# A change to a kernel

A Trainium2 kernel in Tile. Each change is traced through the code before it is run; then its result is given, and at the end why.

## The inputs

From the reference program:

~~~python
D_MODEL = 1024
BATCH = 1
SEQ = 1024
DEPTH = 1
N_HEADS = 8
N_KV_HEADS = 2
HEAD_DIM = 64
ATTN_WIDTH = N_HEADS * HEAD_DIM
KV_WIDTH = N_KV_HEADS * HEAD_DIM
WINDOW = 128
ATTN_BLOCK = 128
CONV_CH = 512
CONV_WIDTH = 31
Q_END = ATTN_WIDTH
K_END = Q_END + KV_WIDTH
V_END = K_END + KV_WIDTH
CONV_END = V_END + 2 * CONV_CH
IN_WIDTH = CONV_END + 2 * D_MODEL
N_EXPERTS = 32
TOP_K = 4
D_EXPERT = D_MODEL
SWIGLU_ALPHA = 1.702
SWIGLU_LIMIT = 7.0
MOE_BLOCK = 128
LN_EPS = 1e-5
DEEPNORM_ALPHA = (2 * DEPTH) ** 0.25
DEEPNORM_BETA = (8 * DEPTH) ** -0.25
kernel_name = "hybrid_swa_sink_conformer_moe_deepnorm"
_drawn_inputs = setup_inputs
def setup_inputs(seed: int = 0) -> dict:
    key = jax.random.key(seed)
    ks = jax.random.split(key, 24)
    def nrm(k, shape, scale):
        return jax.random.normal(k, shape, jnp.float32) * scale
    x = nrm(ks[0], (BATCH, SEQ, D_MODEL), 1.0)
    col_scale = jnp.ones((IN_WIDTH,), jnp.float32).at[K_END:V_END].set(DEEPNORM_BETA)
    w_in = nrm(ks[1], (DEPTH, D_MODEL, IN_WIDTH), D_MODEL ** -0.5) * col_scale
    b_in = nrm(ks[2], (DEPTH, IN_WIDTH), 0.02)
    attn_sinks = nrm(ks[3], (DEPTH, N_HEADS), 0.5)
    w_attn_br = nrm(ks[4], (DEPTH, ATTN_WIDTH, D_MODEL), ATTN_WIDTH ** -0.5 * DEEPNORM_BETA)
    conv_w = nrm(ks[5], (DEPTH, CONV_WIDTH, CONV_CH), CONV_WIDTH ** -0.5)
    conv_b = nrm(ks[6], (DEPTH, CONV_CH), 0.02)
    conv_ln_g = 1.0 + nrm(ks[7], (DEPTH, CONV_CH), 0.02)
    conv_ln_b = nrm(ks[8], (DEPTH, CONV_CH), 0.02)
    w_conv_br = nrm(ks[9], (DEPTH, CONV_CH, D_MODEL), CONV_CH ** -0.5 * DEEPNORM_BETA)
    b_conv_br = nrm(ks[10], (DEPTH, D_MODEL), 0.02)
    w_o = nrm(ks[11], (DEPTH, D_MODEL, D_MODEL), D_MODEL ** -0.5 * DEEPNORM_BETA)
    ln1_g = 1.0 + nrm(ks[12], (DEPTH, D_MODEL), 0.02)
    ln1_b = nrm(ks[13], (DEPTH, D_MODEL), 0.02)
    w_router = nrm(ks[14], (DEPTH, D_MODEL, N_EXPERTS), D_MODEL ** -0.5)
    b_router = nrm(ks[15], (DEPTH, N_EXPERTS), 0.01)
    w_up = nrm(ks[16], (DEPTH, N_EXPERTS, D_MODEL, 2 * D_EXPERT), D_MODEL ** -0.5)
    b_up = nrm(ks[17], (DEPTH, N_EXPERTS, 2 * D_EXPERT), 0.02)
    w_down = nrm(ks[18], (DEPTH, N_EXPERTS, D_EXPERT, D_MODEL), D_EXPERT ** -0.5 * DEEPNORM_BETA)
    b_down = nrm(ks[19], (DEPTH, N_EXPERTS, D_MODEL), 0.02)
    ln2_g = 1.0 + nrm(ks[20], (DEPTH, D_MODEL), 0.02)
    ln2_b = nrm(ks[21], (DEPTH, D_MODEL), 0.02)
    return {"x": x, "w_in": w_in, "b_in": b_in, "attn_sinks": attn_sinks, "w_attn_br": w_attn_br,
            "conv_w": conv_w, "conv_b": conv_b, "conv_ln_g": conv_ln_g, "conv_ln_b": conv_ln_b,
            "w_conv_br": w_conv_br, "b_conv_br": b_conv_br, "w_o": w_o, "ln1_g": ln1_g, "ln1_b": ln1_b,
            "w_router": w_router, "b_router": b_router, "w_up": w_up, "b_up": b_up,
            "w_down": w_down, "b_down": b_down, "ln2_g": ln2_g, "ln2_b": ln2_b}
def setup_inputs(seed=0):
    import zlib
    import numpy as np
    out = dict(_drawn_inputs(seed))
    spreads = {}
    factors = {'b_in': 5.049,
     'attn_sinks': 8.0,
     'conv_b': 5.464,
     'conv_ln_g': 7.29,
     'conv_ln_b': 8.0,
     'b_conv_br': 3.73,
     'b_router': 4.316,
     'b_up': 8.0,
     'b_down': 6.532,
     'ln2_g': 2.951,
     'ln2_b': 2.749}
    for name, (base, spread) in spreads.items():
        noise = np.random.default_rng([zlib.crc32(name.encode()), seed]).standard_normal(out[name].shape)
        drawn = base * np.exp(spread * noise) if base else spread * noise
        out[name] = jnp.asarray(drawn.astype(out[name].dtype))
    for name, factor in factors.items():
        out[name] = (out[name] * factor).astype(out[name].dtype)
    return out
~~~

## The kernel

This version passes the check below. Parts that the changes do not touch are left out, as marked.

~~~python
import math
from contextlib import ExitStack
import concourse.bass as bass
import concourse.tile as tile
from concourse import mybir
from concourse.masks import make_identity
from concourse._compat import with_exitstack
F32 = mybir.dt.float32
F32R = mybir.dt.float32r
BF16 = mybir.dt.bfloat16
I32 = mybir.dt.int32
U32 = mybir.dt.uint32
# ... lines 13 to 15 left out
PSUM = bass.MemoryType.PSUM
DRAM = bass.MemoryType.DRAM
P = 128
S = 1024
D = 1024
NB = 8
KC = 8
NE = 32
TOPK = 4
# ... lines 25 to 39 left out
NORD = 7
MID = 16
T_AT, RT, LOG, SEL = (18, 22), 2, 6, 9
TQ = 9
TA, TB, TC, TD, TE = 0, 2, 3, 7, 2
AHEAD = 6
BROW, BC, ACTB, XG = 2, 3, 3, 3
# ... lines 47 to 56 stand in the diff
                              ln1_b, w_router, b_router, w_up, b_up, w_down, b_down, ln2_g, ln2_b, out):
    nc = tc.nc
    x, w_in, b_in = x[0], w_in[0], b_in
    w_attn_br, w_conv_br, w_o = w_attn_br[0], w_conv_br[0], w_o[0]
    conv_w, w_router = conv_w[0], w_router[0]
    w_up, b_up, w_down, b_down = w_up[0], b_up[0], w_down[0], b_down[0]
    out = out[0]
    const = ctx.enter_context(tc.tile_pool(name="const", bufs=1))
    dram = ctx.enter_context(tc.tile_pool(name="dram", bufs=1, space=DRAM))
    ident = const.tile([P, P], F32, name="ident")
    make_identity(nc, ident)
    eps_t = const.tile([P, 1], F32, name="eps_t")
    nc.vector.memset(eps_t, EPS)
    hd = dram.tile([S + 3 * P, D], F32, name="hd")
    yd = dram.tile([S + 3 * P, D], F32, name="yd")
    bud = {w: dram.tile([NE, 2 * D], F32, name=f"bud{w}") for w in (P, 32)}
    xti = dram.tile([P, 2], I32, name="xti")
    tab = dram.tile([NE * TR, 2], F32, name="tab")
    def split(hi, lo, src):
        nc.scalar.activation(hi, src, AF.Copy)
        nc.vector.tensor_tensor(lo, src, hi.bitcast(F32), op=ALU.subtract)
# ... lines 78 to 81 left out
    def acc(name):
        return ps.tile([P, 512], F32, name=name, tag="acc", bufs=5)
    def trp(name):
        return ps.tile([P, 512], F32, name=name, tag="tr", bufs=3)
    class Expert:
        def __init__(self, pfx, cap, ev, idx, fast=True):
            self.pfx, self.cap, self.ev = pfx, cap, ev
            self.m, self.gi, self.si = idx
            full, rest = divmod(cap, P)
            self.full = full
            self.blocks = [(P, i * P) for i in range(full)]
            c = full * P
            for w in (64, 32):
                if rest & w:
# ... lines 96 to 101 stand in the diff
            self.xg, self.x = {}, {}
            self.act = {}
            self.aT = {}
            self.ys = {}
            self.brow = {}
        def t(self, tag, name, shape, dt=F32, bufs=2):
            return mo.tile(list(shape), dt, name=f"{self.pfx}{name}", tag=tag, bufs=bufs)
        def fetch(self, row=None):
            if row is None:
                row = self.ev(nc.gpsimd) * TR
            for i, (w, c) in enumerate(self.blocks):
                for g in range(P // w):
                    nc.gpsimd.dma_start(self.m[g * w:(g + 1) * w, i, :], tab[bass.ds(row + c, w), :])
        def indices(self):
            r = slice(0, self.nb)
            nc.vector.tensor_copy(self.gi[:, r], self.m[:, r, 0])
            for i, (w, c) in enumerate(self.blocks):
                if w < P:
                    nc.vector.tensor_scalar(self.si[:, i:i + 1], self.m[:, i, 0:1], float(P // w),
                                            (g32 if w == 32 else g64), op0=ALU.mult, op1=ALU.add)
        def gather(self, i):
            w = self.blocks[i][0]
            xg = self.xg[i] = self.t("xg", f"xg{i}", [P, D], bufs=XG)
            nc.gpsimd.indirect_dma_start(out=xg[:w, :], out_offset=None, in_=hd[:, :],
                                         in_offset=bass.IndirectOffsetOnAxis(ap=self.gi[:w, i:i + 1], axis=0))
        def x_T(self, i):
            w = self.blocks[i][0]
            if w == P and self.split:
                self.x[i] = tuple(self.t(f"x{a}{w}", f"x{a}{i}", [P, KC, w], F32R) for a in "hl")
# ... lines 131 to 133 left out
            for k0 in range(0, KC, n):
                t = trp(f"{self.pfx}xt{i}{k0}")
                for k in range(n):
                    nc.tensor.transpose(t[:, k * w:(k + 1) * w], self.xg[i][:w, (k0 + k) * P:(k0 + k + 1) * P],
                                        ident[:w, :w])
# ... lines 139 to 141 left out
                else:
                    nc.scalar.activation(self.x[i][0][:, k0:k0 + n, :], tv, AF.Copy)
        def load(self, s):
            ev = self.ev()
            self.raw[s], self.held[s] = [], []
            for h in range(2):
                raw = self.wslot(s, f"w{s}{h}")
                if s < 8:
                    v, k = s // 4, 2 * (s % 4) + h
                    src = w_up[bass.ds(ev, 1), k * P:(k + 1) * P, v * S:(v + 1) * S]
                else:
                    src = w_down[bass.ds(ev, 1), (s - 8) * 256:(s - 7) * 256, :].rearrange(
                        "e (p j) n -> p (e j) n", j=2)[:, h, :]
                nc.sync.dma_start(raw, src)
                self.raw[s].append(raw)
        def wslot(self, s, name, dt=F32):
            early = [j for j in wfree if (j in wraw) == (name[0] == "w")]
            i = early[0] if early else wfree[0]
            wfree.remove(i)
            wraw.discard(i)
            self.held[s].append(i)
            return mo.tile([P, D], dt, name=f"{self.pfx}{name}", tag=f"W{i}", bufs=1)
        def split_w(self, s, h):
            if self.split:
# ... lines 166 to 168 left out
                if not self.keep:
                    wraw.add(self.held[s][0])
                    wfree.append(self.held[s].pop(0))
                self.hi.setdefault(s, []).append(hi)
                self.lo.setdefault(s, []).append(lo)
        def load_row(self, u):
            if any(w == P for w, c in self.blocks):
                row = self.brow[u] = self.t("brow", f"br{u}", [1, 512], bufs=BROW)
                nc.gpsimd.dma_start(row, bud[P][bass.ds(self.ev(nc.gpsimd), 1), u * 512:(u + 1) * 512])
        def load_bias(self, v):
            for i, (w, c) in enumerate(self.blocks):
                if w < P:
                    ng = P // w
                    bg = self.bias[v, i] = self.t(f"bg{w}", f"bg{i}{v}", [P, 8 * w])
                    src = bud[P if w == 64 else 32][bass.ds(self.ev(nc.gpsimd), 1), v * S:(v + 1) * S].rearrange(
                        "e (g n) -> e g n", g=ng)
                    for g in range(ng):
                        nc.gpsimd.dma_start(bg[g * w:(g + 1) * w], src[:, g].to_broadcast([w, 8 * w]))
        def bias_of(self, u):
            if u in self.brow:
                bc = self.t("bc", f"bc{u}", [P, 512], bufs=BC)
                nc.gpsimd.partition_broadcast(bc, self.brow.pop(u))
                for i, (w, c) in enumerate(self.blocks):
                    if w == P:
                        self.bias[u // 2, i, u % 2] = bc
        def mm(self, s, before=None, between=None):
            if s < 8 and s % 4 == 0 or s == 8:
                self.acc = [[acc(f"{self.pfx}{'d' if s == 8 else 'u'}{s}{i}{h}") for h in range(2 if w == P else 1)]
                            for i, (w, c) in enumerate(self.blocks)]
            raw, hi, lo = self.raw.pop(s), self.hi.pop(s, None), self.lo.pop(s, None)
            order = list(range(self.nb))[::-1 if s % 2 else 1]
            for n, i in enumerate(order):
                w, c = self.blocks[i]
                if between and n and s % 2 == 0 and w < P and self.blocks[order[n - 1]][0] == P:
                    between()
                    between = None
                if before:
# ... lines 206 to 212 stand in the diff
                        terms = [(lhs[0], hi[kk]), (lhs[0], lo[kk]), (lhs[1], hi[kk])]
# ... lines 214 to 220 stand in the diff
                    else:
                        for j, (a, b) in enumerate(terms):
                            for g in range(ng):
                                if s < 8 and w == 32:
                                    rhs = b.rearrange("p (a f b t) -> p a b f t", a=2, b=2, t=2)[:, g // 2, g % 2]
                                else:
                                    rhs = b[:, g * 8 * w:(g + 1) * 8 * w]
                                nc.tensor.matmul(self.acc[i][0][g * w:(g + 1) * w, :8 * w], a[:, k, :], rhs,
                                                 start=st and j == 0, stop=sp and j == len(terms) - 1)
            wfree.extend(self.held.pop(s))
            return between
        def swiglu(self, v, i, h=0):
            w = self.blocks[i][0]
# ... lines 234 to 237 left out
            nc.vector.tensor_tensor(tt, self.acc[i][h][:, :n], self.bias[(v, i, h) if w == P else (v, i)], op=ALU.add)
            sg = self.t("sg", f"sg{v}{i}{h}", [P, n // 2])
            nc.scalar.activation(sg, tt[:, 0::2], AF.Sigmoid, scale=SWA)
# ... lines 241 to 245 left out
        def swiglus(self, v):
            for i, (w, c) in reversed(list(enumerate(self.blocks))):
                for h in range(2 if w == P else 1):
                    self.swiglu(v, i, h)
        def act_T(self, v, i):
            w = self.blocks[i][0]
            if v == 0:
                if w == P and self.split:
                    self.aT[i] = tuple(self.t(f"a{a}{w}", f"a{a}{i}", [P, KC, w], F32R) for a in "hl")
                else:
                    self.aT[i] = (self.t(f"ah{w}", f"ar{i}", [P, KC, w]),)
            t = trp(f"{self.pfx}aT{i}{v}")
            nq = w // 32
            k0 = 4 * v
            av = self.act[v, i].rearrange("p (g f j) -> p g j f", f=P, j=min(w // 32, 2))
            for q in range(nq):
                nc.tensor.transpose(t[:, q * P:(q + 1) * P], av[:, q // 2, q % 2, :] if w == P else av[:, 0, q, :],
                                    ident)
# ... lines 264 to 266 left out
            else:
                tv = t[:, :nq * P].rearrange("p (k t) -> p k t", t=w)
                dst = [a[:, k0:k0 + 4, :] for a in self.aT[i]]
            if len(dst) == 2:
                split(dst[0], dst[1], tv)
            else:
                nc.scalar.activation(dst[0], tv, AF.Copy)
# ... lines 274 to 280 stand in the diff
        def scatter(self):
            for i, (w, c) in enumerate(self.blocks):
                ix = self.gi[:, i:i + 1]
                if w < P or i:
                    ix = self.si[:, i:i + 1]
                if w == P and i:
                    nc.gpsimd.tensor_copy(ix, self.gi[:, i:i + 1])
                s = nc.gpsimd.indirect_dma_start(out=yd.rearrange("t (c d) -> (t c) d", c=P // w),
                                                 out_offset=bass.IndirectOffsetOnAxis(ap=ix, axis=0),
                                                 in_=self.ys.pop(i), in_offset=None, compute_op=ALU.add)
                if self.full > 1 and w == P:
                    tc.declare_no_dep(s.ins, group=f"add{self.pfx}", reason="a token has one slot of an expert")
                    tc.add_to_no_dep_group(f"add{self.pfx}", s.ins)
    with ExitStack() as dctx:
        dn = dctx.enter_context(tc.tile_pool(name="dn", bufs=1))
        wctx = ExitStack()
        wp = wctx.enter_context(tc.tile_pool(name="wp", bufs=2))
        ps = dctx.enter_context(tc.tile_pool(name="ps", bufs=1, space=PSUM))
        dctx.enter_context(tc.manual_schedule())
        def slot(tag, name, dt=F32, shape=(P, S)):
            return dn.tile(list(shape), dt, name=name, tag=tag)
        def mmps(name):
            return ps.tile([P, 512], F32, name=name, tag="mm", bufs=3)
        def tmp(name, shape=(P, S)):
            return wp.tile(list(shape), F32, name=name, tag="tmp", bufs=4)
# ... lines 306 to 330 left out
        def in_cols(*cols):
            n = P // len(cols)
            return [((slice(None), slice(None), slice(i * n, (i + 1) * n)),
                     w_in[:, c0:c0 + n].rearrange("(k p) n -> p k n", p=P)) for i, c0 in enumerate(cols)]
        U = []
        xin = []
        def load_x(b):
            t = slot(f"O{b}", f"xin{b}")
            nc.sync.dma_start(t, x[b * P:(b + 1) * P, :])
            xin.append(t)
        QM = dn.tile([P, KC, S], F32, name="qkv", tag="QM")
# ... lines 342 to 356 left out
        def post_q(c):
            def post(h, sl, t):
                nc.scalar.activation(Q[c][:, sl], t, AF.Identity, bias=bq[:, c:c + 1])
            return post
        def post_k(h, sl, t):
            nc.scalar.activation(KT[:, sl], t, AF.Identity, bias=bin_c(4))
        vf = []
        def post_v(h, sl, t):
            if h == 0:
                vf.append(tmp("v"))
            nc.scalar.activation(vf[0][:, sl], t, AF.Identity, bias=bin_c(5))
        A, SG = [], {}
        def post_ug(c):
            def post(h, sl, t):
                if h == 0:
                    SG[c] = tmp(f"sg{c}")
                nc.scalar.activation(SG[c][:, sl], t, AF.Sigmoid, bias=bin_c(10 + c))
# ... lines 374 to 379 left out
        GT, M, GB = {}, [], {}
        def post_ga(c):
            def post(h, sl, t):
                if h == 0:
                    GT[c] = tmp(f"gt{c}")
                nc.scalar.activation(GT[c][:, sl], t, AF.Sigmoid, bias=bin_c(14 + c))
            return post
        def post_ya(c):
            def post(h, sl, t):
                if not M:
                    M.append(dn.tile([P, KC, S], F32, name="merged", tag="QM"))
                nc.vector.tensor_tensor(M[0][:, c, sl], t, GT[c][:, sl], op=ALU.mult)
            return post
        def post_gb(c):
            def post(h, sl, t):
                if h == 0:
                    GB[c] = slot(f"O{c}", f"gb{c}")
                nc.scalar.activation(GB[c][:, sl], t, AF.Sigmoid, bias=bin_c(22 + c))
# ... lines 398 to 406 left out
        U.append(Unit("uk", in_cols(Q_END), KC, X, post_k))
        U.append(Unit("uvv", in_cols(K_END), KC, X, post_v))
        for c in range(4):
            U.append(Unit(f"ug{c}", in_cols(V_END + 512 + c * P), KC, X, post_ug(c)))
            U.append(Unit(f"uv{c}", in_cols(V_END + c * P), KC, X, post_uv(c)))
            if c == 0:
                for q in range(4):
                    U.append(Unit(f"uq{q}", in_cols(q * 64, (q + 4) * 64), KC, X, post_q(q)))
# ... lines 415 to 420 left out
        for c in range(KC):
            U.append(Unit(f"gb{c}", in_cols(C_END + D + c * P), KC, X, post_gb(c)))
        for c in range(KC):
            U.append(Unit(f"yb{c}", [(slice(None), w_conv_br[:, cols(c)].rearrange("(c p) n -> p c n", p=P))], 4,
                          lambda: (ZH, ZL), post_yb(c)))
        def ahead(i):
            if i + 2 < len(U):
                U[i + 2].load()
            if i + 1 < len(U):
                U[i + 1].split()
        def run_unit(i, mid=None, hooks={}):
            ahead(i)
# ... lines 433 to 453 left out
        for c in range(4):
            a = slot(f"A{c}", f"a{c}", shape=(P, PAD + S))
            nc.gpsimd.memset(a[:, :PAD], 0.0)
            A.append(a)
# ... lines 458 to 465 left out
        for t in (hd, yd):
            for i in range(3):
                nc.gpsimd.dma_start(t[S + i * P:S + (i + 1) * P, :], zt)
# ... lines 469 to 471 left out
        nc.gpsimd.iota(it[:, :, 0], pattern=[[1, tq]], base=S, channel_multiplier=0,
# ... lines 473 to 476 left out
        nc.vector.tensor_copy(swap[:, 0:64], ident[:, 64:128])
        nc.vector.tensor_copy(swap[:, 64:128], ident[:, 0:64])
        def columns():
            t = ps.tile([P, 512], F32, name="pcol_ps", tag="o", bufs=1)
            nc.tensor.transpose(t[:, :50], prow, ident[:50, :50])
            nc.vector.tensor_copy(pcol, t[:, :50])
            t = ps.tile([P, 512], F32, name="cw_ps", tag="pt", bufs=2)
            for c in range(4):
                nc.tensor.transpose(t[:, c * CW:(c + 1) * CW], cwr[:, c * P:(c + 1) * P], ident[:CW, :CW])
# ... lines 486 to 549 left out
        def scores(b, cs=(0, 2)):
            k0, W = keys(b)
# ... lines 552 to 569 left out
        def softmax(b):
            k0, W = keys(b)
# ... lines 572 to 579 left out
            for j in range(8):
                nc.scalar.activation(sc[j][:, :W], sc[j][:, :W], AF.Exp, bias=nm[:, j:j + 1],
                                     accum_out=dsum[:, j:j + 1])
            DS[b] = es, dsum
        def normalise(b):
            k0, W = keys(b)
# ... lines 586 to 741 left out
        M = M[0]
        wctx.close()
        wp = dctx.enter_context(tc.tile_pool(name="wp2", bufs=2, reuse_waits="tile"))
        rt = ctx.enter_context(tc.tile_pool(name="rt", bufs=1, side="right", reuse_waits="tile"))
        LG = []
        for i, ap in enumerate((ln1_g, ln1_b)):
            row = slot(f"C{i}", f"lrow{i}", shape=(1, D))
            nc.sync.dma_start(row, ap)
            bc = slot(f"A{i}", f"lbc{i}")
            nc.gpsimd.partition_broadcast(bc, row)
            LG.append(bc)
# ... lines 753 to 763 left out
        before = rt.tile([P, P], BF16, name="before")
        nc.gpsimd.memset(before, 1.0)
        nc.gpsimd.affine_select(before, before, pattern=[[1, P]], compare_op=ALU.is_gt, fill=0.0, base=0,
# ... lines 767 to 769 left out
        IDX = (rt.tile([P, NE, 4, 2], F32, name="slt"), rt.tile([P, NE, 4], I32, name="gi"),
               rt.tile([P, NE, 4], I32, name="si"))
# ... lines 772 to 776 left out
        for c in sorted(set(CAPS)):
            i, n = CAPS.index(c), CAPS.count(c)
            nc.gpsimd.memset(capr[:, i:i + n], float(c))
        id4 = wp.tile([P, NE], F32, name="id4", tag="id4", bufs=1)
        nc.gpsimd.tensor_copy(id4, ident[:, 0:NE])
        for g in range(1, P // NE):
            nc.gpsimd.tensor_tensor(id4, id4, ident[:, g * NE:(g + 1) * NE], op=ALU.add)
        ida = wp.tile([P, P], F32, name="ida", tag="ida", bufs=1)
        nc.gpsimd.tensor_scalar(ida, ident, ALPHA, None, op0=ALU.mult)
# ... lines 786 to 797 left out
        MS, ST, RG, WO, YB, DST = {}, {}, {}, {}, {}, {}
        def wo_split(b):
            MS[b] = tuple(wp.tile([P, KC, P], F32R, name=f"m{a}{b}", tag=f"w{a}") for a in "hl")
            split(MS[b][0], MS[b][1], M[:, :, b * P:(b + 1) * P])
        def wo_mm(b, h, mid={}):
# ... lines 803 to 805 left out
            for ml, W in ((MS[b][0], WH), (MS[b][0], WL), (MS[b][1], WH)):
                for k in range(KC):
                    nc.tensor.matmul(t, ml[:, k, :], W[k][:, sl], start=n == 0, stop=n == 3 * KC - 1)
# ... lines 809 to 811 left out
            if h == 0:
                ST[b] = wp.tile([P, 2, 6], F32, name=f"st{b}", tag="st")
            WO[b, h] = t
        def wo_post(b, h):
            sl = halves[h]
            nc.vector.scalar_tensor_tensor(HB[b][:, sl], HB[b][:, sl], ALPHA, WO[b, h], op0=ALU.mult, op1=ALU.add)
            nc.vector.bn_stats(ST[b][:, h, :], HB[b][:, sl])
        def ln1(b, mid=None):
            hb = HB[b]
            mv = wp.tile([P, 2], F32, name=f"mv{b}", tag="mv")
            nc.vector.bn_aggr(mv, ST[b])
            rstd = wp.tile([P, 1], F32, name=f"rstd{b}", tag="rstd")
            nc.scalar.activation(rstd, mv[:, 1:2], AF.Sqrt, bias=eps_t)
            if mid:
                mid()
            nc.vector.reciprocal(rstd, rstd)
            for sl in halves:
                nc.vector.scalar_tensor_tensor(hb[:, sl], hb[:, sl], mv[:, 0:1], LG[0][:, sl], op0=ALU.subtract, op1=ALU.mult)
# ... lines 830 to 834 left out
        def route_T(b, is_=range(2)):
# ... lines 836 to 838 left out
            for i in is_:
                t = ps.tile([P, 512], F32, name=f"hTp{b}{i}", tag="s", bufs=2)
                for k in range(4):
                    nc.tensor.transpose(t[:, k * P:(k + 1) * P], HB[b][:, (4 * i + k) * P:(4 * i + k + 1) * P], ident)
                nc.scalar.activation(hT[:, 4 * i:4 * i + 4, :], t.rearrange("p (k t) -> p k t", k=4), AF.Copy)
        def route(b):
            hT = HT.pop(b)
# ... lines 846 to 852 left out
        def select(b):
            t, part = LGP.pop(b)
# ... lines 855 to 858 left out
            ng, ex, es = sm(b, "ng", [1]), sm(b, "ex", [TOPK]), sm(b, "esum", [1])
            nc.vector.max(top, lgt)
            nc.vector.tensor_scalar(ng, top[:, 0:1], -1.0, None, op0=ALU.mult)
            nc.scalar.activation(ex, top[:, :TOPK], AF.Exp, bias=ng, accum_out=es)
# ... lines 863 to 865 left out
            nc.vector.tensor_tensor(e4, iota0[:, None, :].to_broadcast([P, TOPK, NE]),
                                    tif[:, :, None].to_broadcast([P, TOPK, NE]), op=ALU.is_equal)
            nc.vector.tensor_reduce(mk, e4.rearrange("p k e -> p e k"), axis=AX.X, op=ALU.add)
# ... lines 869 to 873 left out
            RG[b] = (e4, ex, es, tif)
        def rank(b):
            e4, ex, es, tif = RG[b]
            t = mmps(f"rkp{b}")
            nc.tensor.matmul(t[:, :NE], before, MSK[:, b, :], start=True, stop=b == 0)
            if b:
                nc.tensor.matmul(t[:, :NE], onesb, CM[:, b, :], start=False, stop=True)
            nc.vector.reciprocal(es, es)
            nc.vector.tensor_scalar(REC[:, b, :, 1], ex, es, None, op0=ALU.mult)
            e4r, rk, dst = sm(b, "e4r", [TOPK, NE]), sm(b, "rk", [TOPK]), sm(b, "dst", [TOPK], I32)
            nc.vector.tensor_tensor(e4r, e4, t[:, None, :NE].to_broadcast([P, TOPK, NE]), op=ALU.mult)
            nc.vector.tensor_reduce(rk, e4r, axis=AX.X, op=ALU.add)
            nc.vector.scalar_tensor_tensor(dst, tif, float(TR), rk, op0=ALU.mult, op1=ALU.add)
            RG[b], DST[b] = e4, dst
        def place(b):
            for k in range(TOPK):
                nc.gpsimd.tensor_scalar(REC[:, b, k, 0:1], prt, float(b * P), None, op0=ALU.add)
                i = nc.gpsimd.indirect_dma_start(out=tab[:, :], out_offset=bass.IndirectOffsetOnAxis(
                    ap=DST[b][:, k:k + 1], axis=0), in_=REC[:, b, k, :], in_offset=None)
                tc.declare_no_dep(i.ins, group="place", reason="every token has a slot of its own")
                tc.add_to_no_dep_group("place", i.ins)
        def weigh(b):
            e4 = RG[b]
            e4g, rg = sm(b, "e4g", [TOPK, NE]), sm(b, "rg", [3, NE], F32R)
            nc.vector.tensor_tensor(e4g, e4, REC[:, b, :, 1][:, :, None].to_broadcast([P, TOPK, NE]), op=ALU.mult)
            gt = sm(b, "gt", [NE])
            nc.vector.tensor_reduce(gt, e4g.rearrange("p k e -> p e k"), axis=AX.X, op=ALU.add)
            eng = nc.gpsimd if b < NB - 2 else nc.vector
            eng.tensor_copy(rg[:, 0:2, :], gt[:, None, :].to_broadcast([P, 2, NE]))
            eng.tensor_tensor(rg[:, 2, :], gt, rg[:, 0, :].bitcast(F32), op=ALU.subtract)
            RG[b] = rg
        def ranks_T(b):
            n = 3 * NE
            t = ps.tile([P, 512], F32, name=f"rgp{b}", tag="o", bufs=1)
            nc.tensor.transpose(t[:n, :P], RG[b].rearrange("p g e -> p (g e)").bitcast(F32), ident)
            nc.scalar.activation(RGT[:n, b, :], t[:n, :P], AF.Copy)
# ... lines 910 to 912 left out
        def y_init(b):
            yi = slot("O3" if b == NB - 1 else f"O{4 + b % 2}", f"yi{b}")
            for h, sl in enumerate(halves):
                nc.vector.scalar_tensor_tensor(yi[:, sl], HB[b][:, sl], ALPHA, YB[b, h], op0=ALU.mult, op1=ALU.add)
            (nc.sync if b < NB - 3 else nc.scalar).dma_start(yd[b * P:(b + 1) * P, :], yi)
        def y_ps(b, tag):
            for h, sl in enumerate(halves):
# ... lines 920 to 922 left out
        def y_out(b):
            yi = slot(f"O{4 + b % 2}", f"yi{b}")
            for h, sl in enumerate(halves):
                nc.scalar.activation(yi[:, sl], YB[b, h], AF.Copy)
            nc.scalar.dma_start(yd[b * P:(b + 1) * P, :], yi)
        small = lambda n, sh, dt=F32: rt.tile(list(sh), dt, name=n, tag=n)
# ... lines 929 to 934 left out
        def order():
# ... lines 936 to 941 left out
            nc.vector.tensor_reduce(erank, cmp, axis=AX.X, op=ALU.add)
# ... lines 943 to 947 left out
        nc.gpsimd.tensor_copy(bcol[:, 1, :], prt[:NE].to_broadcast([NE, P]))
        gated = [0]
        def expert_of(j):
            ev = {}
            def value(eng=None):
                key = gated[0], eng
                if key not in ev:
                    src = (ids, ids2)[gated[0]]
# ... lines 956 to 962 stand in the diff
            last = b == NB - 1
            if 1 <= b < NB - 2:
                wo_load(b + 2)
            wo_mm(b, 0, dict(zip(T_AT, (lambda: route_T(b - 1, (0,)), lambda: route_T(b - 1, (1,))))) if b else {})
            wo_post(b, 0)
            if b == 1:
                nc.scalar.activation(bd[:3 * NE], bdr[:3 * NE], AF.Copy)
                nc.gpsimd.tensor_tensor(bd[NE:2 * NE], bdr[NE:2 * NE], bd[NE:2 * NE].bitcast(F32), op=ALU.subtract)
            if not last:
                wo_split(b + 1)
            sel = {RT: lambda: ranks_T(b - 2) if b > 1 else None, LOG: lambda: route(b - 1), SEL: lambda: select(b - 1)} if b else {}
            if not last:
# ... lines 975 to 999 left out
        nc.scalar.activation(ids, t[0:1, 64:64 + NE], AF.Copy)
# ... lines 1001 to 1014 left out
        for e in ex[:2]:
            e.fetch()
            e.indices()
        t = ps.tile([P, 512], F32, name="ccol_ps", tag="o", bufs=1)
        ccol = small("ccol", [NE, 1])
        nc.tensor.matmul(t[:NE, 0:1], CM[:, NB, :], onesb[:, 0:1], start=True, stop=True)
        nc.vector.tensor_copy(ccol, t[:NE, 0:1])
    mctx = ExitStack()
    mo = mctx.enter_context(tc.tile_pool(name="mo", bufs=2, reuse_waits="tile"))
    ps = ctx.enter_context(tc.tile_pool(name="mps", bufs=2, space=PSUM, reuse_waits="tile"))
# ... lines 1025 to 1039 stand in the diff
                while t >= 0 and q < min(2 * t + AHEAD, 2 * total):
                    if q // 2 >= nl:
                        return free >= 2
                    e = G[q // 2][0]
                    if e.split:
                        free -= 2
                        if free < 0:
                            return False
                        free += not e.keep
                    q += 1
                if t >= 0:
                    e = G[t][0]
                    free += (6 if e.keep else 4) if e.split else 2
            return True
        def split_ahead(g, n=AHEAD):
            nonlocal nsplit
            while nsplit < min(2 * g + n, 2 * total):
                t = nsplit // 2
                G[t][0].split_w(G[t][1], nsplit % 2)
                nsplit += 1
        def load_ahead(g):
            nonlocal nloaded
            while nloaded < total and fits(g):
                G[nloaded][0].load(G[nloaded][1])
                nloaded += 1
        def overflow():
            t = trp("scnt_ps")
# ... lines 1067 to 1069 left out
            nc.vector.tensor_tensor(over, t[:, 0:NE], capr, op=ALU.subtract)
# ... lines 1071 to 1073 left out
            for m in range(1, S // P):
# ... lines 1075 to 1083 left out
            nc.vector.tensor_reduce(xcol[:, 1:2], cum2, axis=AX.X, op=ALU.add)
            nc.vector.tensor_tensor(cum, cum, nx, op=ALU.subtract)
# ... lines 1086 to 1088 left out
            nc.vector.tensor_reduce(xcol[:, 0:1], idr, axis=AX.X, op=ALU.add)
            nc.vector.tensor_tensor(cum, cum, nx, op=ALU.mult)
            nc.vector.tensor_reduce(xcol[:, 2:3], cum, axis=AX.X, op=ALU.add)
            nc.vector.scalar_tensor_tensor(xcol[:, 2:3], prt, float(P), xcol[:, 2:3], op0=ALU.mult, op1=ALU.add)
            nc.vector.scalar_tensor_tensor(xcol[:, 1:2], xcol[:, 0:1], float(TR), xcol[:, 2:3], op0=ALU.mult, op1=ALU.add)
            nc.vector.tensor_scalar(xcol[:, 1:2], xcol[:, 1:2], float(NE * TR - P), None, op0=ALU.min)
            xci = small("xci", [P, 2], I32)
# ... lines 1096 to 1126 stand in the diff
            if dve:
                st = mo.tile([P, 2, 6], F32, name=f"fst{b}", tag="fst")
                for h, sl in enumerate(HALVES):
                    nc.vector.bn_stats(st[:, h, :], y[:, sl])
                mv = mo.tile([P, 2], F32, name=f"fmv{b}", tag="fmv")
                nc.vector.bn_aggr(mv, st)
# ... lines 1133 to 1145 stand in the diff
            nc.scalar.activation(s[:, 3], s[:, 2], AF.Sqrt, bias=eps_t, scale=1.0 / D)
            nc.vector.reciprocal(s[:, 3], s[:, 3])
            for b in bs:
                y = FY.pop(b)
                nc.vector.scalar_tensor_tensor(y, y, F["s"][:, 3, b:b + 1], F["w", 1], op0=ALU.mult, op1=ALU.add)
                nc.sync.dma_start(out[b * P:(b + 1) * P, :], y)
        def fin_blocks(*bs):
            for b in bs:
                if b >= 0:
# ... lines 1155 to 1223 stand in the diff
            if not todo[g]:
                del todo[g]
            for f, a in fs:
                if of(f.__name__):
                    f(*a)
        for g in range(FIRST):
            G[g][0].load(G[g][1])
            nloaded += 1
        for e, i in blocks[:XG]:
            e.gather(i)
# ... lines 1234 to 1237 left out
        e = ex[0]
        e.x_T(0)
        split_ahead(-1)
        for g in sorted(g for g in todo if g < 0):
            behind(g)
        nc.vector.tensor_copy(bcol[:, 0, :], ccol[0:NE].to_broadcast([NE, P]))
        for g, (e, s) in enumerate(G):
            split_ahead(g)
            between = e.mm(s, (lambda i: e.x_T(i) if i else None) if g == 0 else None,
                           lambda: behind(g, lambda name: name in ("x_T", "act_T")))
            if between:
                between()
            if g == 200:
                overflow()
# ... lines 1252 to 1260 stand in the diff
        with tc.For_i(0, nxv, 1) as it:
            xe = mo.tile([1, 2], I32, name="xe", tag="xe")
            nc.sync.dma_start(xe, xti[bass.ds(it, 1), :])
            ev = {n: n.value_load(xe[0:1, 0:1], min_val=0, max_val=NE - 1) for n in (nc.sync, nc.gpsimd)}
            row = nc.gpsimd.value_load(xe[0:1, 1:2], min_val=0, max_val=NE * TR - P)
            idx = [mo.tile([P, 4, 2], F32, name="xm", tag="xm"), mo.tile([P, 4], I32, name="xgi", tag="xgi"), None]
            e = Expert("x", P, lambda eng=nc.sync: ev[eng], idx, fast=False)
            e.fetch(row)
            e.indices()
            e.gather(0)
            e.x_T(0)
            for s in range(12):
                e.load(s)
                e.mm(s)
                if s in (3, 7):
# ... lines 1276 to 1279 left out
                    e.act_T(s // 4, 0)
            e.scale_out(0)
            e.scatter()
        for b in range(NB):
            fin_load(b, f"W{b}", "ry")
# ... lines 1285 to 1287 left out
_INS = ['x', 'w_in', 'b_in', 'attn_sinks', 'w_attn_br', 'conv_w', 'conv_b', 'conv_ln_g', 'conv_ln_b', 'w_conv_br',
        'b_conv_br', 'w_o', 'ln1_g', 'ln1_b', 'w_router', 'b_router', 'w_up', 'b_up', 'w_down', 'b_down', 'ln2_g',
        'ln2_b']
_OUTS = [((1, S, D), 'float32')]
def kernel(**inputs):
# ... lines 1293 to 1299 left out
    for name in _INS:
        a = _np.ascontiguousarray(inputs[name])
        arrays[f"in_{name}_dram"] = a
        args.append(nc.dram_tensor(f"in_{name}_dram", a.shape, _mybir.dt.from_np(a.dtype), kind="ExternalInput").ap())
    for i, (shape, dtype) in enumerate(_OUTS):
        dt = _mybir.dt.from_np(_np.dtype(dtype))
        args.append(nc.dram_tensor(f"out_{i}_dram", shape, dt, kind="ExternalOutput").ap())
# ... lines 1307 to 1310 left out
~~~

## The check

Each version is built for the chip and then run in the instruction-level simulator with its race detector on. The run must end, and the outputs must be finite and agree with the reference within bounds. A version can fail by a data race, a semaphore race, a deadlock, NaN or inf, wrong values, a read of memory that it has not written, or a refusal by the build. The simulator fills memory that was never written with NaN and refuses most reads of bytes that still belong to an earlier tile. Tile gives a tile its slot at its first write; tiles of one tag take their slots in the order in which the code first writes them, while other ready work may be reordered; a deadlock over slots is found when the kernel is built.

## Change 1, to the kernel above

~~~diff
--- before.py
+++ after.py
@@ -47,10 +47,13 @@
 V_AT, S_AT = (2, 3, 4, 5, 7), (0, 3)
 CAPS = [320, 288, 256, 256, 256, 256, 192, 192, 192, 160, 160, 160, 160, 128, 128, 128,
         128, 128, 128, 96, 96, 96, 96, 96, 64, 64, 64, 64, 64, 64, 64, 64]
-PAIRS = [(6, 31), (1, 30), (13, 19), (2, 29), (9, 14), (3, 28), (10, 15), (0, 27), (21, 22), (4, 26), (8, 20), (16, 23),
-         (11, 17), (7, 24), (12, 18), (5, 25)]
+LANES = [([6, 7, 8, 9, 10, 11, 12], [13, 14, 15, 16, 17, 18, 31]),
+         ([0, 2, 1, 3, 4], [24, 19, 25, 20, 26, 21, 27, 22, 28, 23, 29, 30])]
+LAST = 5
+UNITS = {128: 12, 64: 8, 32: 5}
 TR = 9 * P
-FDVE = (0, 2, 5)
+FDVE = ()
+RING = 4
 @with_exitstack
 def kernel_body(ctx: ExitStack, tc: tile.TileContext, x, w_in, b_in, attn_sinks, w_attn_br,
                               conv_w, conv_b, conv_ln_g, conv_ln_b, w_conv_br, b_conv_br, w_o, ln1_g,
@@ -96,6 +99,7 @@
                     self.blocks.append((w, c))
                     c += w
             self.nb = len(self.blocks)
+            self.tail = False
             self.split = fast and full > 0
             self.keep = any(w < P for w, c in self.blocks)
             self.raw, self.held, self.hi, self.lo, self.bias = {}, {}, {}, {}, {}
@@ -206,7 +210,10 @@
                     before(i)
                 lhs = self.x[i] if s < 8 else self.aT[i]
                 ng = P // w
-                for kk in range(2):
+                by = [(kk, range(2)) for kk in range(2)]
+                if s == 11 and self.tail:
+                    by = [(kk, (h,)) for h in range(2) for kk in range(2)]
+                for kk, hs in by:
                     k = 2 * (s % 4) + kk if s < 8 else 2 * (s - 8) + kk
                     st, sp = k == 0, k == KC - 1
                     if w == P and self.split:
@@ -214,7 +221,7 @@
                     else:
                         terms = [(lhs[0], raw[kk])]
                     if w == P:
-                        for h in range(2):
+                        for h in hs:
                             for j, (a, b) in enumerate(terms):
                                 nc.tensor.matmul(self.acc[i][h], a[:, k, :], b[:, h * 512:(h + 1) * 512],
                                                  start=st and j == 0, stop=sp and j == len(terms) - 1)
@@ -274,7 +281,7 @@
         def scale_out(self, i):
             w = self.blocks[i][0]
             n = D * w // P
-            ys = self.ys[i] = self.t(f"ys{w}", f"ys{i}", [P, n])
+            ys = self.ys[i] = self.t("xl128" if self.tail else f"ys{w}", f"ys{i}", [P, n])
             for h, a in enumerate(self.acc[i]):
                 m = min(n, 512)
                 nc.scalar.activation(ys[:, h * m:(h + 1) * m], a[:, :m], AF.Copy, scale=self.m[:, i, 1:2])
@@ -956,7 +963,25 @@
                     ev[key] = (eng or nc.sync).value_load(src[0:1, j:j + 1], min_val=0, max_val=NE - 1)
                 return ev[key]
             return Expert(f"p{j}", CAPS[j], value, [t[:, j] for t in IDX])
-        ex = [expert_of(j) for pair in PAIRS for j in pair]
+        seq = []
+        for heavy, light in LANES:
+            hs, ls = ([(j, ph) for j in lane for ph in range(3)] for lane in (heavy, light))
+            work = lambda j: sum(UNITS[w] for w in (P,) * (CAPS[j] // P) + tuple(w for w in (64, 32) if CAPS[j] & w))
+            tot, done, n = sum(work(j) for j, ph in hs), 0, 0
+            for m, (j, ph) in enumerate(hs):
+                seq.append((j, ph))
+                done += work(j)
+                run = []
+                while n < len(ls) and not (ls[n][1] == 2 and (ls[n][0], 1) in run) and (not run or (
+                        len(ls) - n >= len(hs) - m and 2 * (n + 1) * tot <= 2 * len(ls) * done + 3 * tot)):
+                    run.append(ls[n])
+                    n += 1
+                seq += run
+            assert n == len(ls)
+        seq += [(LAST, ph) for ph in range(3)]
+        xj = {j: expert_of(j) for j, ph in seq}
+        ex = list(xj.values())
+        ex[-1].tail = True
         wo_load(2)
         wo_split(0)
         for b in range(NB):
@@ -1025,15 +1050,16 @@
     wfree, wraw = list(range(NSL)), set()
     with tc.manual_schedule():
         NS = 12
-        pairs = [(ex[n], ex[n + 1]) for n in range(0, NE, 2)]
-        G = [(e, 4 * ph + s) for pair in pairs[:-1] for ph in range(3) for e in pair for s in range(4)]
-        G += [(e, s) for e in pairs[-1] for s in range(NS)]
+        G = [(xj[j], 4 * ph + s) for j, ph in seq for s in range(4)]
         total = len(G)
         pos = {(e.pfx, s): g for g, (e, s) in enumerate(G)}
         nloaded = 0
+        kept = []
         nsplit = 0
         def fits(g):
             free, q, nl = len(wfree) - 2, nsplit, nloaded + 1
+            if g >= pos[last.pfx, 0] - 8:
+                free -= RING + 1 - len(kept)
             if free < 0:
                 return False
             for t in range(g + 1, total):
@@ -1096,31 +1122,25 @@
             nc.vector.tensor_copy(xci, xcol[:, 0:2])
             nc.sync.dma_start(xti[:, :], xci)
         last = ex[-1]
-        assert [w for w, c in last.blocks] == [64]
+        assert [w for w, c in last.blocks] == [P, P]
         FY, F = {}, {}
         HALVES = (slice(0, 512), slice(512, 1024))
-        in_halves = lambda ap: ap.rearrange("t (c d) -> (t c) d", c=2)
         def fin_const():
             for i, ap in enumerate((ln2_g, ln2_b)):
                 t = F["w", i] = mo.tile([P, D], F32, name=f"l2w{i}", tag="xg", bufs=XG)
                 nc.gpsimd.dma_start(t, ap.to_broadcast([P, D]))
-            for i, ap in enumerate((ln2_g, ln2_b)):
-                t = F["h", i] = mo.tile([P, 512], F32, name=f"l2h{i}", tag="bc", bufs=BC)
-                for h, sl in enumerate(HALVES):
-                    nc.gpsimd.dma_start(t[h * 64:(h + 1) * 64], ap[:, sl].to_broadcast([64, 512]))
-            av, df = (mo.tile([P, P], F32, name=n, tag=n, bufs=1) for n in ("f_av", "f_df"))
-            for h in range(2):
-                nc.vector.tensor_tensor(av[:, h * 64:(h + 1) * 64], ident[:, 0:64], ident[:, 64:128], op=ALU.add)
-            nc.vector.tensor_scalar(av, av, 0.5, None, op0=ALU.mult)
-            nc.vector.tensor_tensor(df, ident, av, op=ALU.subtract)
-            F["av"], F["df"] = av, df
             F["s"] = mo.tile([P, 4, NB], F32, name="f_s", tag="f_s", bufs=1)
+            while len(kept) < RING + 1:
+                kept.append(wfree.pop())
         def fin_gather():
-            F["y"] = mo.tile([P, 512], F32, name="yg", tag="ys64", bufs=2)
-            nc.gpsimd.indirect_dma_start(out=F["y"], out_offset=None, in_=in_halves(yd),
-                                         in_offset=bass.IndirectOffsetOnAxis(ap=last.si[:, 0:1], axis=0))
-        def fin_load(b, tag, pfx="fy"):
-            FY[b] = mo.tile([P, D], F32, name=f"{pfx}{b}", tag=tag, bufs=1 if tag[0] == "W" else 2)
+            for i in range(2):
+                F["y", i] = mo.tile([P, D], F32, name=f"yg{i}", tag="xh128", bufs=2)
+                nc.gpsimd.indirect_dma_start(out=F["y", i], out_offset=None, in_=yd[:, :],
+                                             in_offset=bass.IndirectOffsetOnAxis(ap=last.gi[:, i:i + 1], axis=0))
+        def fin_load(b, tag=None, pfx="fy"):
+            if tag is None:
+                tag = f"W{kept[b % RING]}"
+            FY[b] = mo.tile([P, D], F32, name=f"{pfx}{b}", tag=tag, bufs=1)
             nc.gpsimd.dma_start(FY[b], yd[b * P:(b + 1) * P, :])
         def fin_stats(b, dve=False):
             y, s = FY[b], F["s"][:, :, b:b + 1]
@@ -1133,13 +1153,10 @@
                 nc.vector.tensor_scalar(s[:, 1], mv[:, 0:1], -1.0, None, op0=ALU.mult)
                 nc.vector.tensor_scalar(s[:, 2], mv[:, 1:2], float(D), None, op0=ALU.mult)
             else:
-                for i, f in enumerate((AF.Copy, AF.Square)):
-                    o = mo.tile([P, D], F32, name=f"fo{b}{i}", tag="ys128")
-                    if i == 0:
-                        nc.scalar.activation(o, y, AF.Copy, accum_out=s[:, 0])
-                        nc.scalar.activation(s[:, 1], s[:, 0], AF.Copy, scale=-1.0 / D)
-                    else:
-                        nc.scalar.activation(o, y, AF.Square, bias=s[:, 1], accum_out=s[:, 2])
+                o = mo.tile([P, D], F32, name=f"fo{b}", tag=f"W{kept[RING]}", bufs=1)
+                nc.scalar.activation(o, y, AF.Copy, accum_out=s[:, 0])
+                nc.scalar.activation(s[:, 1], s[:, 0], AF.Copy, scale=-1.0 / D)
+                nc.scalar.activation(o, y, AF.Square, bias=s[:, 1], accum_out=s[:, 2])
             nc.vector.scalar_tensor_tensor(y, y, s[:, 1], F["w", 0], op0=ALU.add, op1=ALU.mult)
         def fin_out(*bs):
             s = F["s"][:, :, bs[0]:bs[-1] + 1]
@@ -1155,69 +1172,86 @@
                     fin_stats(b, b in FDVE)
                 else:
                     fin_out(~b)
-        def fin_slots():
-            y = F["y"]
-            nc.vector.scalar_tensor_tensor(y, last.acc[0][0], last.m[:, 0, 1:2], y, op0=ALU.mult, op1=ALU.add)
-            st = mo.tile([P, 6], F32, name="fsts", tag="fst")
-            nc.vector.bn_stats(st, y)
-            mv = mo.tile([P, 2], F32, name="fmvs", tag="fmv")
+        def fin_slots(i):
+            y = F["y", i]
+            st = mo.tile([P, 2, 6], F32, name=f"fsts{i}", tag="fst")
+            for h, sl in enumerate(HALVES):
+                nc.vector.scalar_tensor_tensor(y[:, sl], last.acc[i][h], last.m[:, i, 1:2], y[:, sl], op0=ALU.mult, op1=ALU.add)
+                nc.vector.bn_stats(st[:, h, :], y[:, sl])
+            mv = mo.tile([P, 2], F32, name=f"fmvs{i}", tag="fmv")
             nc.vector.bn_aggr(mv, st)
-            t = trp("fsp")
-            nc.tensor.matmul(t[:, 0:2], F["av"], mv, start=True, stop=True)
-            nc.tensor.matmul(t[:, 2:3], F["df"], mv[:, 0:1], start=True, stop=True)
-            s = mo.tile([P, 4], F32, name="fss", tag="fss", bufs=1)
-            nc.vector.tensor_copy(s[:, 0:3], t[:, 0:3])
-            nc.vector.scalar_tensor_tensor(s[:, 3:4], s[:, 2:3], s[:, 2:3], s[:, 1:2], op0=ALU.mult, op1=ALU.add)
-            nc.scalar.activation(s[:, 3:4], s[:, 3:4], AF.Sqrt, bias=eps_t)
-            nc.vector.scalar_tensor_tensor(y, y, s[:, 0:1], F["h", 0], op0=ALU.subtract, op1=ALU.mult)
-            nc.vector.reciprocal(s[:, 3:4], s[:, 3:4])
-            nc.vector.scalar_tensor_tensor(y, y, s[:, 3:4], F["h", 1], op0=ALU.mult, op1=ALU.add)
-        def fin_scatter():
-            nc.gpsimd.indirect_dma_start(out=in_halves(out), out_offset=bass.IndirectOffsetOnAxis(
-                ap=last.si[:, 0:1], axis=0), in_=F["y"], in_offset=None, bounds_check=2 * S - 1, oob_is_err=False)
+            s = mo.tile([P, 1], F32, name=f"fss{i}", tag="fss", bufs=2)
+            nc.scalar.activation(s, mv[:, 1:2], AF.Sqrt, bias=eps_t)
+            nc.vector.scalar_tensor_tensor(y, y, mv[:, 0:1], F["w", 0], op0=ALU.subtract, op1=ALU.mult)
+            nc.vector.reciprocal(s, s)
+            nc.vector.scalar_tensor_tensor(y, y, s, F["w", 1], op0=ALU.mult, op1=ALU.add)
+            nc.gpsimd.indirect_dma_start(out=out[:, :], out_offset=bass.IndirectOffsetOnAxis(
+                ap=last.gi[:, i:i + 1], axis=0), in_=y, in_offset=None, bounds_check=S - 1, oob_is_err=False)
         todo = {}
         rank_of = ("x_T", "swiglus", "act_T", "scale_out", "bias_of", "scatter", "fetch", "indices", "gather", "load_row",
                    "load_bias", "fin_const", "fin_gather", "fin_load", "fin_blocks")
         def at(g, f, *a):
             todo.setdefault(g, []).append((f, a))
-        blocks = [(e, i) for e in ex for i in range(e.nb)]
-        g0 = {e.pfx: pos[e.pfx, 0] for e in ex}
-        tpos = [g0[e.pfx] - (5 if n % 2 == 0 and n else 2) - e.nb + i for n, e in enumerate(ex) for i in range(e.nb)]
+        p0 = [pos[e.pfx, 0] for e in ex]
+        upto = [0]
+        for e, s in G:
+            upto.append(upto[-1] + sum(UNITS[w] for w, c in e.blocks))
+        def ahead(g, units):
+            return max((h for h in range(g) if upto[h + 1] <= upto[g] - units), default=-1)
+        heavy_of = {j for hs, ls in LANES for j in hs} | {LAST}
+        heavy = {xj[j].pfx for j in heavy_of}
+        def heavy_before(g):
+            return next(h for h in range(g - 4, -1, -4) if G[h][0].pfx in heavy)
+        tpos, before = {}, None
         for n, e in enumerate(ex):
-            p = g0[e.pfx] // 24 * 24
+            for i in range(e.nb):
+                if e.pfx in heavy:
+                    tpos[e.pfx, i] = pos[before.pfx, 11] - e.nb + i if before else i - e.nb
+                else:
+                    tpos[e.pfx, i] = heavy_before(p0[n]) + 2 - e.nb + i
+            if e.pfx in heavy:
+                before = e
+        blocks = sorted(((e, i) for e in ex for i in range(e.nb)), key=lambda ei: tpos[ei[0].pfx, ei[1]])
+        for n, e in enumerate(ex):
+            p = tpos[e.pfx, 0]
             if n > 1:
-                at(p - 21, e.fetch)
-                at(p - 17, e.indices)
+                at(max(3, ahead(p, 300)), e.fetch)
+                at(max(7, ahead(p, 230)), e.indices)
             for v in range(2):
                 q = pos[e.pfx, 4 * v]
-                at(min(q, g0[e.pfx] + 1) - 4 if e is last else q - 4, e.load_bias, v)
+                at(q - 4, e.load_bias, v)
                 at(q - 4, e.load_row, 2 * v)
                 at(q - 3, e.load_row, 2 * v + 1)
                 at(q, e.bias_of, 2 * v)
                 at(q + 1, e.bias_of, 2 * v + 1)
                 at(q + 3, e.swiglus, v)
+            q1, q2 = pos[e.pfx, 4], pos[e.pfx, 8]
             for i in range(e.nb):
-                d = -2 if n % 2 and e is not last and e.full == 0 else 0
-                at(pos[e.pfx, 4] + (d or (1 if e.nb > 1 else 0)), e.act_T, 0, i)
-                at(pos[e.pfx, 8] + (d or 0), e.act_T, 1, i)
+                if e.pfx in heavy or e.full:
+                    at(q1 + (1 if e.nb > 1 else 0), e.act_T, 0, i)
+                    at(q2 + (1 if e is last else 0), e.act_T, 1, i)
+                else:
+                    at(q1 + 2 if G[q1 - 1][0] is e else q1 - 2, e.act_T, 0, i)
+                    at(q2 - 2, e.act_T, 1, i)
                 if e is not last:
                     at(pos[e.pfx, 11], e.scale_out, i)
             if e is not last:
-                at(pos[e.pfx, 11] + (0 if e is ex[-2] else 2), e.scatter)
+                at(min(pos[e.pfx, 11] + 2, pos[last.pfx, 0] - 1), e.scatter)
         q = pos[last.pfx, 0]
-        at(q - 3, fin_const)
+        at(q - 1, fin_const)
         for b in range(NB):
-            at(q, fin_load, b, ("xh128", "xl128", "ah128", "al128")[b // 2])
-        at(q + 1, fin_gather)
-        for s, what in ((7, (0, 2)), (8, (1, ~0, ~2)), (9, (3, ~1, 5)), (10, (~3, 4, ~5, ~4)), (11, (6, 7, ~6, ~7))):
+            at(q + (0 if b < RING else 6 + b // 2), fin_load, b)
+        at(q + 8, fin_gather)
+        for s, what in ((4, (0,)), (5, (~0, 1)), (6, (~1, 2)), (8, (~2, 3)), (9, (~3, 4, 5)), (10, (~4, ~5, 6, 7)),
+                        (11, (~6, ~7))):
             at(q + s, fin_blocks, *what)
         for n, (e, i) in enumerate(blocks):
             if n >= XG:
-                f = g0[e.pfx] // 24 * 24
-                at(max(tpos[n - XG], f - 16), e.gather, i)
-        for n, (e, i) in enumerate(blocks):
+                d, o = blocks[n - XG]
+                at(max(tpos[d.pfx, o], ahead(tpos[e.pfx, i], 220)), e.gather, i)
+        for e, i in blocks:
             if e is not ex[0]:
-                at(tpos[n], e.x_T, i)
+                at(tpos[e.pfx, i], e.x_T, i)
         def behind(g, of=lambda f: True):
             fs = sorted(todo.pop(g, ()), key=lambda fa: rank_of.index(fa[0].__name__))
             todo[g] = [fa for fa in fs if not of(fa[0].__name__)]
@@ -1252,9 +1286,10 @@
             load_ahead(g)
             behind(g)
         assert not todo
-        fin_slots()
-        fin_scatter()
-        last.scale_out(0)
+        for i in (1, 0):
+            fin_slots(i)
+        for i in range(2):
+            last.scale_out(i)
     nxv = nc.values_load(nxi[0:1, 0:1], min_val=0, max_val=NPX)
     with tc.If(nxv > 0):
         last.scatter()
~~~

### Trace

1. The diff, in order.
 - `PAIRS` becomes `LANES`, `LAST = 5`, `UNITS`, `RING = 4`; `FDVE` is empty.
 - `Expert.tail` is added. For the tail, step 11 runs by half, and `ys` takes tag `xl128`.
 - `seq`, `xj` and `ex` are built from phases; `G` follows `seq`, and `kept` is added.
 - `fits` reserves W slots. `fin_const` pops five into `kept`; `fin_load` and `fin_stats` use tags `W{kept[..]}`.
 - `fin_gather` and `fin_slots` handle two 128-row blocks in tag `xh128`, and `fin_slots` scatters to `out` through `gi`.
 - The `at(...)` positions for fetch, indices, gather, x_T, act_T, scatter and fin are rewritten, those of fetch, indices, gather and x_T through `tpos` and `ahead`.

2. Expert coverage. `CAPS` has index 0 = 320, 1 = 288, 2-5 = 256, 6-8 = 192, 9-12 = 160, 13-18 = 128, 19-23 = 96, 24-31 = 64. The lanes hold 7+7+5+12 experts, plus expert 5, which makes 32. Expert 5 gives blocks `[P, P]`, so the assertion on `last` holds.

3. Does `assert n == len(ls)` hold? In lane 1 both lists have 21 entries. After the first light phase the second needs `len(ls) - n >= len(hs) - m`, 20 >= 21, which is false; each heavy phase gets exactly one light phase. In lane 2 (15 heavy, 36 light, `tot` = 399) the counts after each heavy phase are 2, 5, 8, 11, 14, 16, 17, 20, 23, 26, 28, 29, 32, 35, 36. The assertion holds. `G` has 384 steps and the last expert starts at 372.

4. The first steps of `G`: 6.0 at 0-3, 13.0 at 4-7, 6.1 at 8-11, 13.1 at 12-15, 6.2 at 16-19. So `pos["p6", 11]` = 19. Expert 6 has blocks 128 and 64, 20 units per step; expert 13 has 12. `upto` reads 0, 20, 40, 60, 80 at step 4, 128 at 8, 208 at 12, 256 at 16, 276 at 17, 296 at 18.

5. x tiles, tag `xh128`, two slots. A heavy expert's x_T stands at `pos[before.pfx, 11] - e.nb + i`, at the earliest in step 8 of `before`, whose x was last read at step 7. In lane 1 one slot serves the heavy and one the light expert. Expert 0 takes two after expert 12 and light 18 have finished reading. No slot is held there by a later reader. Tag 64 holds at most the heavy block and one light block, likewise two.

6. act_T on the tail is at `q2 + 1`, after matmul step 9. Steps 8 and 9 read k = 0..3, written by act_T(0); step 10 reads k = 4, 5, by then written. The order holds.

7. Does `wfree.pop()` in `fin_const` (step 371) meet an empty list? Steps 372 and 373 are split then, four slots each. Loads from 364 on leave five free. Loads made earlier had to fit beside steps 364 and 365, which were split, and eight more steps have been released since, leaving at least 16 slots. It is not empty.

8. The ring: `fin_load(7)` is at q + 6 + 3 = q + 9 with tag `W{kept[3]}`, and `fin_blocks(~3, 4, 5)` is also at q + 9. `rank_of` puts `fin_load` before `fin_blocks`, so the new tile is written ahead of the last readers of `FY[3]` in code order. Is that a cycle? The load is on the GpSimd queue; `fin_out(3)` uses ScalarE, VectorE and a sync DMA, and needs nothing from a later GpSimd instruction. With engines proceeding separately it can be released. The risk is real only if the manual schedule is one global order, which the code does not show.

9. Now the index chain. `gather` reads `self.gi[:w, i:i + 1]`; `indices` writes `gi` from `self.m`; `fetch` writes `m` from `tab`. For experts 6 and 13 the lines `for e in ex[:2]: e.fetch() e.indices()` run first, so the initial `blocks[:XG]` = (6,0), (6,1), (13,0) are served.

10. The third expert, 7. `tpos["p7", 0]` = 19 - 2 = 17 and `tpos["p7", 1]` = 18.
 - Fetch: `max(3, ahead(17, 300))`. 276 - 300 is negative, so `ahead` gives -1 and fetch is at 3.
 - Indices: `max(7, ahead(17, 230))`. The limit is 46, `upto[2]` = 40, so `ahead` is 1 and indices is at 7.
 - Gather of (7,0), n = 3: `max(tpos[d.pfx, o], ahead(17, 220))`, with d, o = (6, 0), tpos -2. The limit is 56, `upto[2]` = 40, so h = 1. The gather is at 1.
 - Gather of (7,1), n = 4: max(-1, `ahead(18, 220)`). The limit is 76, `upto[3]` = 60, h = 2. The gather is at 2.

11. Does anything move those gathers later? `behind(g)` pops the gathers of `todo[g]` after step g and runs them at once. `rank_of` sorts only inside one g. So gather (7,0) is issued after step 1, and `indices` of expert 7 after step 7. Tile dependencies follow code order: the later write of `gi` waits for the earlier read, and never the reverse. The removed lines had fetch at 3, indices at 7 and gather no earlier than f - 16 = 8 for the third expert; that lower bound has gone.

12. Who else writes expert 7's `gi` slice? `IDX` allocates `gi` as `rt.tile([P, NE, 4], I32)`; the printed writers are only `indices` per expert, on `[:, r]`. `scatter` only reads it. Lines 772-776 are left out, so a clear there cannot be seen. On the printed lines, the bytes are unwritten, and an indirect gather from `hd` takes them as row numbers. Even with a hidden clear, expert 7 would gather one fixed row and produce wrong values, as its x is not gathered again.

13. A middle expert: expert 0 follows expert 12 deep in the list. Its fetch is 300 units, indices 230 and gather at least 220 units ahead, in the right order. The fault is confined to the start, where the clamps 3 and 7 exceed the unclamped gather.

14. Weighing: the early gather of expert 7 is fixed by code order and holds on every schedule, at step 1. The ring ordering in step 8 is only possible. The forecast is a read of never-written index bytes (or, through them, an out-of-bounds row); wrong values are the alternative if the hidden lines clear `gi`.

Verdict before the run: it reads memory that it has not written, or goes out of bounds (chance of passing: 6 in 100).

### Result

The version read memory that it had not written, or went out of bounds.

~~~text
RuntimeError: Attempt to read data for sbuf tensor gi_3632 (id: 338) accessed memory that's potentially conflicting with
  - mx6_1733 (line 579, id: 152)
~~~

## Trying a fix

Steps 10 to 12 found this. The refused read is of `gi_3632` (id 338), expert 7's unwritten indices; `mx6_1733` (line 579, id 152) is likely the earlier tile whose bytes they still are. The gather needs the clamp 7 that `indices` has.

~~~diff
--- before.py
+++ after.py
@@ -1249,5 +1249,5 @@
             if n >= XG:
                 d, o = blocks[n - XG]
-                at(max(tpos[d.pfx, o], ahead(tpos[e.pfx, i], 220)), e.gather, i)
+                at(max(7, tpos[d.pfx, o], ahead(tpos[e.pfx, i], 220)), e.gather, i)
         for e, i in blocks:
             if e is not ex[0]:
~~~

Expert 7's two gathers move to step 7, where `rank_of` puts `indices` first, and still precede its `x_T` at 17 and 18. Every later expert has 230 units for `indices` against 220 for `gather`, so the shared clamp keeps the order throughout. The `xg` order is unchanged. The remaining risk is a fault hidden so far, chiefly `fin_load(7)` written ahead of the last readers of `FY[3]`, or a W slot count near the tail. Chance of passing: 77 in 100.

The patched version passed the check.

The run confirms the new order and shows no second fault here; no chip ran it. The patch cures the fault: a gather now stands no earlier than its `indices`, and only expert 7's two move. It gives up only their invalid early start. The forecast's "Every later expert has 230 units for `indices` against 220 for `gather`" is too broad: block 2 of expert 0 has 200. The message names no expert; the pass supports 7.

## Why change 1 failed

The rule of step 11 decides the case: dependencies follow code order, so a write later in that order cannot feed an earlier read. `behind(g)` sets that order here, and `rank_of` sorts only within one step.

The kernel before the change had `max(tpos[n - XG], f - 16)`, which gave 24 - 16 = 8 for the third expert, one step after `indices` at 24 - 17 = 7. With the same floor of 7 as `indices`, `rank_of` now settles the tie. By the code's order a chip would be harmed by the failing version too: stale bytes would be taken as row numbers of `hd`, and x is not gathered again.

The trace in hindsight. Steps 10 and 11 decided it, and their numbers recount.

Step 13 is false in "gather at least 220 units ahead": for block 2 of expert 0, `tpos` of (31, 0) is 145 and wins the `max`. From behind step 145 to step 162 there are 34 + 32 + 68 + 32 + 34 = 200 units. The order after `indices` still holds.

Step 7's four slots for a split step rest on the counts in `fits`, since lines 166 to 168 of `split_w` are left out. Step 12 leaves lines 772-776 open; the message speaks against a clear there that covered the bytes read. The doubt of step 8, `fin_load(7)` ahead of `fin_out(3)`, stands unchanged in the patched version, so it is no fault in this check.

To carry over. When fixed schedule offsets become computed lead distances with separate floors, evaluate producer and consumer positions for the first few items. A floor on `fetch` and `indices` without one on `gather` can reverse them.
